# A change to a kernel

A Trainium2 kernel in raw Bass. Each change is traced through the code before it is run; then its result is given, and at the end why.

## The inputs

From the reference program:

~~~python
D_MODEL = 1024
BATCH = 1
SEQ = 512
DEPTH = 2
HEAD_DIM = 64
ROPE_DIMS = HEAD_DIM // 4
ROPE_THETA = 500000.0
Q_BLOCK = 128
CONV_W = 3
CONV_WIDTH = 512
DIFF_HEADS = 4
DIFF_V_DIM = 2 * HEAD_DIM
NSA_HEADS = 8
NSA_GROUPS = 2
NSA_HPG = NSA_HEADS // NSA_GROUPS
CMP_BLOCK = 32
CMP_STRIDE = 16
SEL_BLOCK = 64
SEL_TOPK = 16
N_LOCAL_SEL = 2
WINDOW = 512
PHI_HIDDEN = 128
BRANCH_WIDTH = 512
N_BRANCHES = 3
D_FF = 2816
ALPHA = (2 * DEPTH) ** 0.25
BETA = (8 * DEPTH) ** -0.25
LN_EPS = 1e-5
NEG = -1e30
BIG = 1e30
COL_SIZES = (CONV_WIDTH, CONV_WIDTH, CONV_WIDTH,
             DIFF_HEADS * 2 * HEAD_DIM, DIFF_HEADS * 2 * HEAD_DIM, DIFF_HEADS * DIFF_V_DIM,
             NSA_HEADS * HEAD_DIM, 6 * NSA_GROUPS * HEAD_DIM, N_BRANCHES * NSA_HEADS,
             N_BRANCHES * D_MODEL)
D_IN = sum(COL_SIZES)
SPLIT_POINTS = tuple(int(c) for c in np.cumsum(COL_SIZES)[:-1])
N_MIXERS = 2
N_A_LAYERS = (DEPTH + 1) // 2
N_B_LAYERS = DEPTH // 2
RMS_EPS = 1e-6
def setup_inputs(seed=0):
    out = dict(first_inputs(seed))
    for name, value in second_inputs(seed + 1).items():
        if name != "x":
            out[name + "_2"] = value
    return out
def setup_inputs(seed=0):
    import zlib
    import numpy as np
    out = dict(_drawn_inputs(seed))
    spreads = {}
    factors = {'diff_lambda': 2.957,
     'diff_subln': 6.569,
     'ffn_conv_b': 3.234,
     'a_gate_b_2': 8.0,
     'b_w1_2': 8.0,
     'b_w2_2': 8.0,
     'b_a0_2': 3.055,
     'b_a1_2': 3.023,
     'b_a2_2': 3.154,
     'b_gn_b_2': 8.0,
     'nsa_cmp_pos': 4.416,
     'a_conv_b_2': 3.256,
     'a_b_out_2': 3.48}
    for name, (base, spread) in spreads.items():
        noise = np.random.default_rng([zlib.crc32(name.encode()), seed]).standard_normal(out[name].shape)
        drawn = base * np.exp(spread * noise) if base else spread * noise
        out[name] = __import__('jax').numpy.asarray(drawn.astype(out[name].dtype))
    for name, factor in factors.items():
        out[name] = (out[name] * factor).astype(out[name].dtype)
    return out
~~~

## The kernel

This version passes the check below. Parts that the changes do not touch are left out, as marked.

~~~python
import concourse.bass as bass
from concourse import mybir
from concourse.alu_op_type import AluOpType as ALU
from contextlib import ExitStack
import math
import numpy as np
F32 = mybir.dt.float32
F32R = mybir.dt.float32r
ACT = mybir.ActivationFunctionType
AXX = mybir.AxisListType.X
P = 128
S = 512
D = 1024
KT = D // P
ST = S // P
DEPTH = 2
HD = 64
# ... lines 18 to 24 left out
FT = DFF // P
# ... lines 26 to 28 left out
SCALE = HD ** -0.5
RING = 4
CHUNK = 8 * P
# ... lines 32 to 48 left out
ROPE_HALF = 8
VSG_N = 2 * P + 3 * NH
PCOL = {}
# ... lines 52 to 66 left out
MH, MT = 4, 2
MEM_TURNED = (6, 6, 6, 0)
K1_BANKS = (4, 6, 7, 5)
F2T = 4 * KT
# ... lines 71 to 79 left out
SUB = 32
# ... lines 81 to 83 left out
HALF = F2T // 2
C_HUP, C_HDN = HALF, 2 * KT
B_MV1 = C_MV // 2 + C_MQ
B_MO = C_MV + C_MQ
B_MFF = B_MO + C_MO
C_TAIL = B_MFF + 2 * (C_HUP + C_HDN)
# ... lines 90 to 100 left out
N_CHUNKS = B_TAIL1 + C_TAIL
SPLIT_RUNS = ((B_LRU, C_LRU_IN), (B_LRU_OUT, C_LRU_OUT + C_TAIL), (B_RWO, C_RWO + C_TAIL))
SPL = CPL - C_PHI
def n_split(c):
    if c < CPL:
        return c if c <= B_PHI else c - C_PHI
    return DEPTH * SPL + sum(min(max(c - b, 0), n) for b, n in SPLIT_RUNS)
# ... lines 108 to 152 left out
def build(nc, a, out, stop=None):
    ctx = ExitStack()
    with ctx:
# ... lines 156 to 159 left out
        ps = ctx.enter_context(nc.psum_tensor("ps", [P, 8, 512], F32))
# ... lines 161 to 171 left out
        X, XL = over("X", 0, KT), over("X_lo", 0, KT, F32R)
# ... lines 173 to 190 left out
        RS = sb("RS", [P, S])
# ... lines 192 to 199 left out
        N, NL = over("N", 56, KT), over("N_lo", 56, KT, F32R)
        ZL2 = over("Z_lo", 16, 28, F32R)
        HW, HL = over("H", 16, HALF), over("H_lo", 16, HALF, F32R)
        HR = over("H_hi", 16 + HALF, HALF, F32R)
        HRF = HR.bitcast(F32)
        PART = over("PART", 48, KT)
# ... lines 206 to 212 left out
        CST = sb("CST", [P, NCST])
        PAR = sb("PAR", [P, NPAR])
        H = sb("PHI", [P, 2, NG, NCMP])
# ... lines 216 to 219 left out
        AM = sb("AM", [P, 2, 4, 4])
# ... lines 221 to 223 left out
        def cst(name):
            c, n = CCOL[name]
            return CST[:, c:c + n]
# ... lines 227 to 230 left out
        used = sem("used")
# ... lines 232 to 236 left out
        out_done = sem("out_done")
# ... lines 238 to 262 left out
        w_hi, w_lo = sem("w_hi"), sem("w_lo")
# ... lines 264 to 344 left out
        def every_block(x):
            return x.rearrange("p (c s) -> p c s", s=32)[:, :, 0]
# ... lines 347 to 350 left out
        def par2(name, i=0, n=None):
            c, m = P2COL[name]
            return PAR2[:, c + i:c + (m if n is None else i + n)]
        def cst2(name, i=0, n=None):
            c, m = C2COL[name]
            return CST2[:, c + i:c + (m if n is None else i + n)]
        par2_in = sem("par2_in")
        cst2_in = sem("cst2_in")
        mem_in = sem("mem_in")
        xr2 = sem("xr2")
        t_ready = sem("t_ready")
        rms_sq, rms_var, rms_std, rms_inv, rms_fac = [sem(f"rms_{k}") for k in ("sq", "var", "std", "inv", "fac")]
        mem_y = sem("mem_y")
        out_add, in_add = sem("out_add"), sem("in_add")
        mup_s = sem("mup_s")
        OUT_BANK = {2: 5, 4: 0, 6: 5, 8: 5, 10: 0, 12: 5}
# ... lines 367 to 372 stand in the diff
        MSQ = Y[:, 0:4, :].rearrange("p t n -> p (t n)").rearrange("p (k s) -> p k s", k=KT)
        MSUM = Y[:, 4, 0:S2]
        MEM_FACTOR, MEM_FACTOR_T = SOLVE_TMP[:, 0:S2], MS[:, 0, 0:2]
        KEYS1 = Z[:, 24:28, :].rearrange("p k s -> p (k s)").rearrange("p (k s) -> p k s", k=KT)
        keys_moved = sem("keys_moved")
        lru_in = sem("lru_in")
        lru_dve = sem("lru_dve")
        LRU_CONV, LRU_Q, LRU_Y = 0, KT, 2 * KT
# ... lines 381 to 391 left out
        mup = sem("mup")
# ... lines 393 to 397 left out
        kk = {k: sem(f"kk_{k}") for k in ("sum", "root", "cast", "done")}
        cum = sem("cum")
        rw = {k: sem(f"rw_{k}") for k in (
            "lora_a", "g2", "exp", "hat", "gram", "ext", "cut", "out0", "out1", "in", "solved", "back", "diag", "r", "prod", "bonus", "bv", "bias",
# ... lines 402 to 409 left out
        def _(sp):
            for j in range(RING):
                sp.dma_start(ring[:, j, :], a["weights"][j]).then_inc(landed[j], 16)
                if j == 0:
                    for h in range(KT // 2):
                        two = slice(2 * h, 2 * h + 2)
                        sp.dma_start(X[:, two, :], a["x"][:, two, :]).then_inc(x_in[h], 16)
            sp.dma_start(CST[:], a["cst"]).then_inc(cst_in, 16)
            sp.dma_start(PAR2[:], a["par2"]).then_inc(par2_in, 16)
            def quads(first, end):
                with sp.Fori(first, end) as q:
                    for j in range(RING):
                        sp.wait_ge(used, q * RING + (j + 1 - RING))
                        sp.dma_start(ring[:, j, :], a["weights"][bass.ds(q * RING + j, 1)]
                                     .rearrange("a p c -> (a p) c")).then_inc(landed[j], 16)
            quads(1, B_RWO // RING)
            sp.wait_ge(rw["diag"], 2 * NC * 16)
            sp.wait_ge(rw["back"], 32)
            for c in range(NC):
                for h in range(2):
                    sp.dma_start(DIAG[c][h * HD:h * HD + HD, QU:2 * QU, :],
                                 D2[1, c // 2, :, h, c % 2 * CH:c % 2 * CH + CH].rearrange("n p t -> p n t")).then_inc(rw["diag"], 16)
            sp.wait_ge(rw["tok"], 6)
            for j in range(RING):
                sp.wait_ge(used, B_RWO - RING + j + 1)
                for part in range(4):
                    cols = slice(part * D // 4, part * D // 4 + D // 4)
                    if j or part:
                        sp.wait_ge(rw["back"], 32 + (3 * j + part) * 16)
# ... lines 439 to 449 stand in the diff
            def arrived(quad, j):
                pe.wait_ge(landed[j], quad * 16 + 16)
            def three(o, lh, ll, rh, rl, start, stop):
                mm(o, lh, rh, start=start, stop=False)
                mm(o, ll, rh, start=False, stop=False)
                return mm(o, lh, rl, start=False, stop=stop)
            def warm(bank, n, t=CST):
                for _ in range(n):
                    mm(ps[:, bank, :], cst("mean"), t[:, 0:S], start=True, stop=True)
# ... lines 459 to 462 left out
            def wh(j, k):
                return RH[:, j, k * P:k * P + P]
            def wl(j, k):
                return RL[:, j, k * P:k * P + P]
            def high_first(split, bank, hi, lo, rounded, at, ready, base, step=1, banks_free=None, lanes=RING - 1):
                def high(k, j):
                    pe.wait_ge(rounded, at + k + 1)
                    if k == 0:
                        pe.wait_ge(w_lo, split + (j + 1))
                        if banks_free is not None:
                            pe.wait_ge(banks_free[0], banks_free[1] + (j + 1))
                    mm(ps[:, bank + j, :], wh(j, k), tile(hi, k), start=k == 0, stop=False)
                    mm(ps[:, bank + j, :], wl(j, k), tile(hi, k), start=False, stop=False)
# ... lines 476 to 491 left out
            def first_quad(split, bank, hi, lo, ready, base, step=1, banks_free=None, lanes=RING - 1, before=None, skewed=False, late=None):
                def step_of(k, j):
                    pe.wait_ge(ready, base + step * (k + 1))
                    if k == 0:
                        if j == 2 and late is not None:
                            late()
                        pe.wait_ge(w_lo, split + (j + 1))
# ... lines 499 to 520 left out
            def product(split, j, bank, hi, lo, between={}):
                pe.wait_ge(w_lo, split + 1)
# ... lines 523 to 527 left out
            def tokens(split, j, part, n, bank=0):
                pe.wait_ge(w_lo, split + 1)
# ... lines 530 to 535 left out
            def shift(l, i):
                pe.wait_ge((x1pre, x2pre)[i], l * RING + RING + 1)
                mm(ps[:, 4, :], cst("mean"), X[:, 0, :], start=True, stop=True).then_inc(ln["sums"], 1)
# ... lines 539 to 547 left out
            def from_turned(bank):
                by = ps[:, bank, :].rearrange("p (b c s) -> p b c s", b=ST, s=32)
# ... lines 550 to 627 left out
            for l in range(DEPTH):
# ... lines 629 to 665 left out
                    ins = nc.tensor.transpose(ps[:, 6, kv * NB:kv * NB + NB], HB[:, kv, :], cst("ident")[0:NB, 0:NB])
# ... lines 667 to 690 left out
                        ins = nc.tensor.transpose(ps[0:NCMP, 4 + h // 4, (h % 4) * P:(h % 4) * P + P], CS[:, qi, h, :], cst("ident"))
# ... lines 692 to 698 left out
                for u in range(NU):
# ... lines 700 to 707 left out
                    if UNITS[u][0] == "diff":
                        between = {KT - 2: lambda: (turn(l, u, 0), turn(l, u, 1))}
                    else:
                        between = {KT - 3: lambda: (turn(l, u, 0), turn(l, u, 1)), KT - 2: lambda: (turn(l, u, 2), turn(l, u, 3))}
# ... lines 712 to 721 left out
                            ins = nc.tensor.transpose(ps[:, 4 + c, t * P:t * P + P], YB[:, t, c, :], cst("ident"))
                        ins.then_inc(ytr, 1)
                def branch(b, p, c):
                    pe.wait_ge(w_lo, W0 + (n_split(B_BR) + c + 1))
# ... lines 726 to 756 left out
                for i in range(2):
                    if i == 1:
                        shift(l, 1)
                    for n in range(4):
# ... lines 761 to 765 left out
                        for c in range(3):
                            f = 3 * n + c
                            pe.wait_ge(up_h, l * FT + min(8 * c + 8, FT) + 2)
                            pe.wait_ge(w_lo, W0 + (i * 12 + n_split(B_DOWN) + f + 1))
                            for k in range(8 * c, min(8 * c + 8, FT)):
                                if last and k == FT - 2:
                                    sums_of(l, 1, KT - 2)
                                ins = three(ps[:, n, :], wh(f % RING, k - 8 * c), wl(f % RING, k - 8 * c), FHR[:, k, :], FL[:, k, :],
# ... lines 774 to 776 left out
                warm(7, 1)
                spread(l, 1)
                warm(7, 2)
            def rms_out(i):
                pe.wait_ge(out_add, OUT_AT[i] * (KT - 2) + KT - 2)
                by_block(5, QS, True, False)
                pe.wait_ge(rms_sq, i * KT + KT)
                by_block(5, SQ2[(KT - 1) % 2], False, True).then_inc(rms_var, 1)
# ... lines 785 to 790 stand in the diff
                mm(ps[:, 5, 0:S2], cst("mean"), MSUM, start=True, stop=True)
                for t in range(2):
                    ins = mm(ps[:, 5, S2 + t:S2 + t + 1], MSUM[:, t * P:t * P + P], cst("mean")[:, 0:1], start=True, stop=True)
                ins.then_inc(rms_var, 1)
            def mem_keys(first, c, bank):
                arrived((first + c) // RING, c % RING)
                for k in range(KT):
                    ins = mm(ps[:, bank, (c % 2) * S2:(c % 2) * S2 + S2], w(c % RING, k), MN[:, k, :], start=(k == 0), stop=(k == KT - 1))
                ins.then_inc(used, 1)
            def gemm(first, tiles, hi, lo, free, base, src, bank=0, event=None, before=None, skewed=False, second=None, third=None, lanes=RING - 1, late=None):
                done = 0
                if src is not None:
                    if skewed:
                        first_quad(n_split(first), bank, hi, lo, src_lo, src, 1, (free, base), lanes, before, skewed, late)
                    else:
                        high_first(n_split(first), bank, hi, lo, src_hi, HI0 + src, src_lo, src, 1, (free, base), lanes)
                    done = 1
                if second is not None:
                    second()
                if event is not None:
                    other = (bank + RING) % 8
                    for j in range(RING):
                        if j == 1:
                            pe.wait_ge(in_add, IN_AT[event] + 1)
                            mm(ps[:, other + 3, :], cst("mean"), SQX[:, 0, :], start=True, stop=True).then_inc(rms_var, 1)
                        if j == 3:
                            pe.wait_ge(rms_std, event + 1)
                        product(n_split(first) + RING + j, j, other + j, hi, lo)
# ... lines 819 to 831 left out
            def tail(l):
# ... lines 833 to 836 left out
                def values(c):
                    half, j = c // RING, c % RING
                    pe.wait_ge(w_lo, n_split(B + c + half * C_MQ) + 1)
# ... lines 840 to 885 left out
                warm(4, 2)
# ... lines 887 to 891 left out
                    for kb in range(2):
                        ins = mm(ps[:, c % 4, :], MV[:, kb, c * P:c * P + P], Z[:, 16 + 2 * h + kb, :], start=(kb == 0), stop=(kb == 1))
                    ins.then_inc(m_o, 1)
                gemm(B + B_MO, C_MO, AH, YL, t_ready, l * 32 + 8, SRC[f"o{l}"], 4)
                rms_out(4 + 6 * l)
                warm(1, 1)
                rms_spread(4 + 6 * l)
                warm(2, 3)
# ... lines 900 to 920 stand in the diff
                pe.wait_ge(lru_dve, LRU_CONV + 4 * half + 4)
                arrived((B_LRU + C_LRU_IN + c) // RING, c)
                if c == 0:
                    pe.wait_ge(rms_std, 2)
                if c == 1:
                    pe.wait_ge(scaled, 4 + C_LRU_IN)
                if c >= 2:
                    pe.wait_ge(lru_gate, 4 * (c - 1))
# ... lines 929 to 938 left out
            warm(3, 3)
            gemm(B_LRU_OUT, C_LRU_OUT, AH, ZL2[:, 16:24, :], t_ready, 0, SRC["lru_out"], skewed=True)
            rms_out(2)
            tail(0)
            for c in range(C_MK):
                if c == 1:
                    rms_spread(6)
                if c == 4:
                    for n in range(KT):
                        pe.wait_ge(rms_sq, 7 * KT + n + 1)
                        ins = mm(ps[:, 0, :], cst("mean"), SQX[:, n, :], start=(n == 0), stop=(n == KT - 1))
                    ins.then_inc(rms_var, 1)
                if c == 6:
                    pe.wait_ge(rms_std, 7)
# ... lines 953 to 1034 left out
            pe.wait_ge(kk["root"], 2)
# ... lines 1036 to 1039 left out
            def diagonal_grams(n):
# ... lines 1041 to 1043 left out
                for c in range(NC):
                    own, t = slice(c % 2 * HD, c % 2 * HD + HD), slice(c * CH, c * CH + CH)
                    for h in range(2):
                        rows = slice(h * HD, h * HD + HD)
# ... lines 1048 to 1107 left out
                        ins = nc.tensor.transpose(dst, src[:, u % 2, i, c, :], cst("ident"))
# ... lines 1109 to 1188 left out
                    ins = nc.tensor.transpose(TURNED[:, i::QU // 2, :], YTOK[u % 2][:, 2 * i:2 * i + 2, :].rearrange("p e x -> p (e x)"), cst("ident"))
# ... lines 1190 to 1239 left out
        def _(act):
# ... lines 1241 to 1303 left out
            for l in range(DEPTH):
# ... lines 1305 to 1312 left out
                def pairs(g):
# ... lines 1314 to 1319 left out
                    for h in (0, HD):
                        for a in (0, ROPE_HALF):
                            src, dst = h + a, h + ROPE_HALF - a
# ... lines 1323 to 1367 left out
                def exps(u, m):
# ... lines 1369 to 1373 left out
                    ins = av(PROB[:, (u % 2) * 4 + m, 0:W], ps[:, m, 0:W], ACT.Exp, bias=AM[:, u % 2, 1, m:m + 1],
                             scale=SCALE, accum_out=AM[:, u % 2, 2, m:m + 1])
# ... lines 1376 to 1383 left out
                for u in range(NU):
# ... lines 1385 to 1407 left out
                    if U_SEL <= u < U_SEL + ST:
# ... lines 1409 to 1411 left out
                        av(SCR[:, t, :], YB[:, t].rearrange("p h d -> p (h d)"), ACT.Square).then_inc(yb_step, 1)
# ... lines 1413 to 1415 left out
                    if u == U_SEL + 8:
                        act.wait_ge(yb_step, l * 7 + 5)
                        av(MS[:, 1, :], MS[:, 0, :], ACT.Sqrt, bias=cst("eps"), scale=1.0 / P).then_inc(yb_step, 1)
# ... lines 1419 to 1421 left out
                def diff_high():
                    for c in range(4):
                        act.wait_ge(ytr, l * 4 + c + 1)
                        av(YH[4 + c], ps[:, 4 + c, :], ACT.Copy, scale=LAM[:, 2 * HD + 6:2 * HD + 7]).then_inc(y_hi, 1)
                def merged_high(*tiles):
                    for n in tiles:
                        act.wait_ge(mg, l * 24 + 4 + 16 + n + 1)
                        av(MR[n], M[n], ACT.Copy, scale=0.5).then_inc(y_hi, 1)
# ... lines 1430 to 1450 left out
                def up(i, first):
                    for e in range(2):
                        act.wait_ge(up_h, l * FT + i * 2 + (e + 1))
                        for v in range(2):
# ... lines 1455 to 1459 left out
                            av(T1[:, j, :], ps[:, j, :], ACT.Identity, bias=PAR[:, bass.ds(f + PCOL["up_b"][0], 1)],
                               scale=PAR[:, bass.ds(f + (PCOL["up_w"][0] + 2 * 2 * FT), 1)]).then_inc(up_a, 1)
# ... lines 1462 to 1478 left out
            def root_table():
                av(JUNK[:], par2("rms_eps"), ACT.Sqrt)
            def root(i, bank=5, cols=S):
                act.wait_ge(rms_var, i + 1)
                av(RS[:, 0:cols], ps[:, bank, 0:cols], ACT.Sqrt, bias=par2("rms_eps")).then_inc(rms_std, 1)
            def late_tiles(c):
                return () if c <= RING else range(2 * (c - RING - 1), 2 * (c - RING) + (c == KT)) if c <= KT else (c,)
            def split_in(residual, gain, first=0, end=KT + 1, slot_at=None):
                for n in range(first, end):
                    if slot_at is not None and n == slot_at[1]:
                        last_slot(slot_at[0])
                    if n < KT:
                        act.wait_ge(xr2, residual * KT + n + 1)
                        av(AH[:, n, :], X[:, n, :], ACT.Copy, scale=gain[:, n:n + 1]).then_inc(src_hi, 1)
                    if n >= 1:
                        av(SQX[:, n - 1, :], X[:, n - 1, :], ACT.Square).then_inc(rms_sq, 1)
            def gain(l, i):
                return par2("ln", (l * 6 + i) * KT, KT)
            def squared(i, n, src, **kw):
                if n >= 2:
                    act.wait_ge(out_add, OUT_AT[i] * (KT - 2) + max(1, n - 2))
                av(SQ2[n % 2], src, ACT.Square, **kw).then_inc(rms_sq, 1)
            def out_tiles(first, i, gain, bank=0, bias=None):
                for n in range(KT):
# ... lines 1503 to 1506 left out
                    if bias is None:
                        squared(i, n, o)
                        av(N[:, n, :], o, ACT.Copy, scale=gain[:, n:n + 1]).then_inc(t_ready, 1)
                    else:
                        squared(i, n, o, bias=par2(bias, n, 1))
                        av(N[:, n, :], o, ACT.Identity, scale=gain[:, n:n + 1], bias=GB[:, n:n + 1]).then_inc(t_ready, 1)
# ... lines 1513 to 1516 left out
            def copies(first, tiles, dst, at, done, func=ACT.Copy, cols=S, bias=None, bank=0, split=True, end=None):
                def quad(i):
                    for j in range(RING):
# ... lines 1520 to 1523 left out
                        av(dst[:, bass.ds(i * RING + (at + j), 1), :], ps[:, bank + j:bank + j + 1, 0:cols], func, **kw).then_inc(done, 1)
# ... lines 1525 to 1532 left out
            def tail(l):
# ... lines 1534 to 1537 left out
                def values_copied(half):
                    for t in range(2):
                        av(MV[:, t, half * 512:half * 512 + 512], ps[:, 6 - 2 * half + t, :], ACT.Copy,
                           scale=MEM_FACTOR_T[:, t:t + 1]).then_inc(mv, 1)
# ... lines 1542 to 1557 left out
                def exps(qi):
# ... lines 1559 to 1561 left out
                    for h in range(MH):
                        ins = av(MP[:, qi % 2, h, :], ps[:, 2 * (qi % 2) + h // 2, (h % 2) * S2:(h % 2) * S2 + S2], ACT.Exp,
                                 bias=AM[:, qi % 2, 1, h:h + 1], scale=(MT * P) ** -0.5, accum_out=AM[:, qi % 2, 2, h:h + 1])
# ... lines 1565 to 1588 left out
                out_tiles(B + B_MO, 4 + 6 * l, gain(l, 3), 4)
                split_in(2 + 3 * l, gain(l, 4), slot_at=((B + B_MFF) // RING, 5))
                for h in range(2):
                    U = B + B_MFF + h * (C_HUP + C_HDN)
                    def up_squares(i, *tiles):
                        for j in tiles:
                            act.wait_ge(mup_r, i * RING + (4 + l * F2T + h * HALF + j + 1))
                            t = bass.ds(i * RING + j, 1) if h else slice(i * RING + j, i * RING + j + 1)
                            av(HW[:, t, :], RELU[:, j:j + 1, :], ACT.Square)
                            av(HR[:, t, :], RELU[:, j:j + 1, :], ACT.Square).then_inc(mup_s, 1)
                    if h == 0:
                        for c in range(C_HUP):
                            if c == RING + 1:
                                root(5 + 6 * l, 3)
                            act.wait_ge(used, U + c + 1)
                            if c:
                                ahead((U + c) // RING, c % RING)
                            for n in late_tiles(c):
                                up_squares(n // RING, n % RING)
                    else:
                        with act.Fori(0, C_HUP // RING) as i:
                            for j in range(RING):
# ... lines 1611 to 1617 stand in the diff
                            n = c // 2
                            if h == 0:
                                av(PART[:, n, :], ps[:, n % 4, :], ACT.Copy).then_inc(t_ready, 1)
                            else:
                                if n == KT - 1:
                                    root_table()
# ... lines 1624 to 1630 stand in the diff
                    act.wait_ge(scaled, 4 + n + 1)
                    av(Z[:, n, :], Z[:, n, :], ACT.Gelu_apprx_tanh if n < KT else ACT.Identity, bias=par2("b_in", n, 1)).then_inc(lru_in, 1)
            for c in range(C_LRU_IN):
                if c == RING + 1:
                    root(0, 7)
                act.wait_ge(used, B_LRU + c + 1)
                if c:
                    ahead((B_LRU + c) // RING, c % RING, B_LRU + C_LRU_IN)
                lru_tiles(*late_tiles(c))
                if c == 1:
                    act.wait_ge(mem_in, 16)
                    av(MSQ, MN, ACT.Square).then_inc(rms_sq, KT)
                if c == 2:
                    act.wait_ge(rms_sq, 2 * KT)
                    for n in range(KT):
                        av(MN[:, n, :], MN[:, n, :], ACT.Copy, scale=par2("mem_norm", n, 1)).then_inc(mem_hi, 1)
# ... lines 1647 to 1649 left out
                if c == 10:
                    act.wait_ge(lru_rate, 1)
                    av(LRU[:, 1, :], LRU[:, 0, :], ACT.Exp, scale=-1.0).then_inc(lru_rate, 1)
# ... lines 1653 to 1655 left out
                if c == 13:
                    act.wait_ge(rms_var, 2)
                    av(MEM_FACTOR, ps[:, 5, 0:S2], ACT.Sqrt, bias=par2("rms_eps"))
                    av(MEM_FACTOR_T, ps[:, 5, S2:S2 + 2], ACT.Sqrt, bias=par2("rms_eps")).then_inc(rms_std, 1)
                    av(JUNK[:], par2("rms_eps"), ACT.Sigmoid)
            def lru_gates(c):
                act.wait_ge(used, B_LRU + C_LRU_IN + c + 1)
                for b in range(4):
                    n = (c // 2) * 4 + b
                    av((T if c % 2 else Y)[:, n, :], ps[:, 4 * ((c + 1) % 2) + b, :], ACT.Sigmoid,
                       bias=par2("gate_b", (c % 2) * KT + n, 1)).then_inc(lru_gate, 1)
# ... lines 1667 to 1671 left out
            for half in range(2):
# ... lines 1673 to 1676 left out
                for n in tiles:
                    av(Z[:, 8 + n, :], Y[:, n, :], ACT.Tanh, scale=LRU[:, 2, n:n + 1]).then_inc(lru_ea, 1)
# ... lines 1679 to 1681 left out
                for n in tiles:
                    av(N[:, n, :], Y[:, n, :], ACT.Exp, scale=LRU[:, 1, n:n + 1]).then_inc(lru_ea, 1)
                    av(Y[:, n, :], Y[:, n, :], ACT.Exp, scale=LRU[:, 3, n:n + 1]).then_inc(lru_ea, 1)
                if half:
                    lru_out_high(2, 3)
                for n in tiles:
                    act.wait_ge(lru_dve, KT + 8 * half + n % 4 + 1)
                    av(Z[:, 8 + n, :], Z[:, 8 + n, :], ACT.Sqrt).then_inc(lru_m, 1)
# ... lines 1690 to 1698 left out
            for n in range(KT):
                act.wait_ge(xr2, 3 * KT + n + 1)
                av(SQX[:, n, :], X[:, n, :], ACT.Square).then_inc(rms_sq, 1)
# ... lines 1702 to 1704 left out
            for n in range(KT):
# ... lines 1706 to 1709 left out
                av(VH[n], by_chunk(o), ACT.Square, scale=par2("k_k", n, 1)).then_inc(rkv, 1)
# ... lines 1711 to 1719 left out
            av(ROWS, ps[:, 7, 0:P], ACT.Sqrt).then_inc(kk["root"], 1)
            av(JUNK[:], par2("rms_eps"), ACT.Sigmoid)
            act.wait_ge(mix, 6 * KT)
            for n in range(KT):
                act.wait_ge(lora, 2 + n)
                av(N[:, n, :], ps[:, 1 + n % 3, :], ACT.Sigmoid, bias=par2("w0", n, 1)).then_inc(lw, 1)
# ... lines 1726 to 1729 left out
                av(BH[n], by_chunk(ps[:, 4 + n % 3, :]), ACT.Sigmoid, bias=par2("a0", n, 1)).then_inc(la, 1)
            def exps(n):
# ... lines 1732 to 1738 left out
                av(by_chunk(Y[:, 8 + n % 2, :]), BH[n], ACT.Identity, scale=par2("k_a", n, 1), bias=GB[:, n:n + 1]).then_inc(rw["exp"], 1)
# ... lines 1740 to 1743 left out
            def diagonal(n):
# ... lines 1745 to 1747 left out
                for h in range(2):
                    for b in range(P // SUB):
                        rows = slice(b * SUB, b * SUB + SUB)
# ... lines 1751 to 1784 left out
            def bias(n):
                act.wait_ge(rw["bv"], n + 1)
                av(N[:, n, :], N[:, n, :], ACT.Identity, bias=par2("gn_b", n, 1)).then_inc(rw["bias"], 1)
# ... lines 1788 to 1824 left out
            def output_squared(u):
                act.wait_ge(rw["center"], u + 1)
                av(YSQ, YTOK[u % 2], ACT.Square).then_inc(rw["sq"], 1)
# ... lines 1828 to 1874 left out
        def _(dve):
# ... lines 1876 to 2009 left out
            v.tensor_copy(MASK[:, 0:P], cst("ident"))
            v.tensor_copy(MASK[:, P:2 * P], cst("maskneg")).then_inc(const_r, 1)
            for l in range(DEPTH):
# ... lines 2013 to 2083 left out
                def compressed_maxima():
                    v.tensor_reduce(CM[:, 0, :], csf, AXX, ALU.max)
                    dve.drain()
                    tt(csf, csf, CM[:, 0, :].unsqueeze(2).to_broadcast([P, ST * NH, NCMP]), ALU.subtract).then_inc(cs_step, 1)
                def compressed_sums():
# ... lines 2089 to 2099 left out
                    tt(csf, csf, CM[:, 3, :].unsqueeze(2).to_broadcast([P, ST * NH, NCMP]), ALU.mult).then_inc(cs_step, 1)
# ... lines 2101 to 2192 left out
            def inverse_root(i, cols=S):
                dve.wait_ge(rms_std, i + 1)
                v.reciprocal(RS[:, 0:cols], RS[:, 0:cols])
                dve.drain()
            def add_square(i, n):
                dve.drain()
                dve.wait_ge(rms_sq, i * KT + n + 1)
                tt(QS, SQ2[0] if n == 1 else QS, SQ2[n % 2], ALU.add).then_inc(out_add, 1)
            def squares(i):
                for n in range(1, KT - 1):
                    add_square(i, n)
            def low_of(gain, base):
                def part(n):
                    dve.wait_ge(src_hi, HI0 + base + n + 1)
                    stt(NL[:, n, :], X[:, n, :], gain[:, n:n + 1], XHF[:, n, :], ALU.mult, ALU.subtract).then_inc(src_lo, 1)
                return part
            def residual(i, lo=None):
                dve.wait_ge(rms_std, i + 1)
                v.transpose(RS[:, P:2 * P], RS[:, 0:P])
                dve.drain()
                v.reciprocal(RS[:, 0:P // 32], every_block(RS[:, P:2 * P])).then_inc(rms_inv, 1)
                dve.wait_ge(rms_fac, OUT_AT[i] + 1)
                scaled_n = ps[:, SCALED_BANK[i], :]
                for t in range(KT + 1):
                    if t < KT:
                        dve.drain()
                        tt(scaled_n, N[:, t, :], ps[:, OUT_BANK[i], :], ALU.mult)
                    if t >= 1 and lo is not None:
                        lo(t - 1)
                    if t < KT:
# ... lines 2223 to 2240 stand in the diff
                    dve.wait_ge(rms_sq, i * KT + n + 1)
                    ins = tt(SQX[:, 0, :], SQX[:, 0, :], SQX[:, n, :], ALU.add)
                    if n < KT - 1:
                        dve.drain()
                ins.then_inc(in_add, 1)
            def remainders(lo, whole, base, first=0, end=KT):
                for n in range(first, end):
                    dve.wait_ge(src_hi, HI0 + base + n + 1)
                    remainder(lo[:, n, :], whole[:, n, :], XHF[:, n, :], src_lo)
            def gain(l, i):
                return par2("ln", (l * 6 + i) * KT, KT)
            def tail(l):
                B = B_TAIL0 if l == 0 else B_TAIL1
                residual(2 + 6 * l, low_of(gain(l, 2), SRC[f"q{l}"]))
                in_squares(3 + 6 * l)
                inverse_root(3 + 6 * l)
                for n in range(KT):
                    dve.wait_ge(used, B + RING + n + 1)
                    tt(Z[:, n, :], ps[:, n, :], RS[:], ALU.mult).then_inc(scaled, 1)
# ... lines 2260 to 2266 left out
                for qi in range(ST):
# ... lines 2268 to 2270 left out
                    v.reciprocal(AM[:, qi % 2, 3, :], AM[:, qi % 2, 2, :])
                    dve.drain()
                    p = MP[:, qi % 2]
                    tt(p, p, AM[:, qi % 2, 3, :].unsqueeze(2).to_broadcast([P, MH, S2]), ALU.mult).then_inc(m_p, 1)
# ... lines 2275 to 2278 left out
                residual(4 + 6 * l, low_of(gain(l, 4), SRC[f"up{l}"]))
                last = n_split(B + B_MFF) + RING - 1
                dve.wait_ge(w_hi, last + 1)
                dve.wait_ge(w_lo, last)
                remainder(RL[:, RING - 1, :], ring[:, RING - 1, :], RH[:, RING - 1, :].bitcast(F32), w_lo)
                in_squares(5 + 6 * l)
                inverse_root(5 + 6 * l)
                for h in range(2):
                    U = B + B_MFF + h * (C_HUP + C_HDN)
                    def up(i, bank):
                        for j in range(RING):
                            dve.wait_ge(used, i * RING + (U + j + 1))
                            stt(RELU[:, j, :], ps[:, bank + j, :], 0.0, RS[:], ALU.max, ALU.mult).then_inc(mup_r, 1)
                            t = bass.ds(i * RING + j, 1) if h else slice(i * RING + j, i * RING + j + 1)
                            dve.wait_ge(mup_s, i * RING + (l * F2T + h * HALF + j + 1))
                            remainder(HL[:, t, :], HW[:, t, :], HRF[:, t, :], mup)
                    if h == 0:
                        for i in range(C_HUP // RING):
                            up(i, 0 if i == 1 else RING)
# ... lines 2298 to 2309 stand in the diff
            def lru_scaled(*tiles):
                for n in tiles:
                    dve.wait_ge(used, B_LRU + n + 1)
                    tt(Z[:, n, :], ps[:, n if n < KT else n % RING, :], RS[:], ALU.mult).then_inc(scaled, 1)
            def mem_low(l):
                dve.wait_ge(mem_hi, KT + l + 1)
                remainder(MNL, MN, MNHF, mem_lo)
            def mem_keys(first, dst, bank):
                for i in range(C_MK // 2):
                    dve.wait_ge(used, first + 2 * i + 2)
                    tt(dst[:, 2 * i:2 * i + 2, :], ps[:, bank[i], :].rearrange("p (k s) -> p k s", k=2),
                       MEM_FACTOR.unsqueeze(1).to_broadcast([P, 2, S2]), ALU.mult).then_inc(mq, 1)
            lru_scaled(0, 1, 2, 3)
            dve.wait_ge(rms_sq, 2 * KT)
# ... lines 2324 to 2327 left out
            lam = par2("lam")
# ... lines 2329 to 2374 left out
            for half in range(2):
# ... lines 2376 to 2381 left out
                for n in tiles:
                    dve.wait_ge(lru_ea, 12 * half + 4 + 2 * (n % 4) + 1)
                    stt(Z[:, 8 + n, :], N[:, n, :], 1.0, Z[:, 8 + n, :], ALU.add, ALU.mult).then_inc(lru_dve, 1)
# ... lines 2385 to 2402 left out
            dve.wait_ge(rms_std, 2)
# ... lines 2404 to 2409 left out
            def mixed(m, mu, n):
                stt(MIX[m % 2][n], Y[:, n, :], par2("mu", mu * KT + n, 1), N[:, n, :], ALU.mult, ALU.add).then_inc(mix, 1)
# ... lines 2412 to 2442 left out
            dve.wait_ge(kk["root"], 1)
            ts(ROWS, ROWS, 1e-12, None, ALU.max)
            dve.drain()
            v.reciprocal(ROWS, ROWS).then_inc(kk["root"], 1)
# ... lines 2447 to 2464 left out
            def r_hat(n):
                dve.wait_ge(used, B_R + n + 1)
                tt(AR[:, 0, n, :], ps[:, (B_R + n) % 4, :], N[:, n, :], ALU.mult).then_inc(rw["r"], 1)
# ... lines 2468 to 2470 left out
                stt(by_chunk(TMP[n % 2]), by_chunk(AR[:, 0, n, :]), par2("r_k", n, 1), KH[n], ALU.mult, ALU.mult).then_inc(rw["prod"], 1)
            def bonus_value(n):
                dve.wait_ge(rkv, 4 + KT + n + 1)
                dve.wait_ge(rw["bonus"], n + 1)
                tt(by_chunk(N[:, n, :]), VH[n], by_chunk(ps[:, 4 + n % 2, :]), ALU.mult).then_inc(rw["bv"], 1)
            def solve(i, first, end):
                m = SOLVE[:, i]
                for s in range(first, end):
# ... lines 2479 to 2481 left out
                    rows, cols = SUB - 1 - s, s + 1
# ... lines 2483 to 2503 left out
            def masked(u, src, ready, mask, dst, done):
# ... lines 2505 to 2507 left out
                tt(B[dst].rearrange("p (b q) a t -> p b q (a t)", b=2), src.rearrange("p b (q x) -> p b q x", q=2), m, ALU.mult).then_inc(rw[done], 1)
# ... lines 2509 to 2526 left out
            def normed(u):
                y = YTOK[u % 2]
                dve.wait_ge(rw["root"], u + 1)
# ... lines 2530 to 2532 left out
            def gated(u):
                B, n0, t, c = unit(u)
                dve.wait_ge(rw["bias"], n0 + QU)
# ... lines 2536 to 2552 left out
            def state(u):
# ... lines 2554 to 2559 left out
                tt(B["sh"], st, MID[:, 2, n0:n0 + QU, c:c + 1].to_broadcast([P, QU, HD]), ALU.mult).then_inc(rw["sh"], 1)
# ... lines 2561 to 2567 left out
            for u in range(RU):
# ... lines 2569 to 2589 left out
                if U_WO < u < U_WO + RING:
                    j = u - U_WO - 1
                    dve.wait_ge(w_hi, n_split(B_RWO) + j + 1)
                    tt(RL[:, j, :], ring[:, j, :], RH[:, j, :].bitcast(F32), ALU.subtract).then_inc(w_lo, 1)
# ... lines 2594 to 2604 left out
        def _(pool):
            def remainder(split, j):
                pool.wait_ge(w_hi, split + 1)
                nc.gpsimd.tensor_tensor(RL[:, j, :], ring[:, j, :], RH[:, j, :].bitcast(F32), ALU.subtract).then_inc(w_lo, 1)
# ... lines 2609 to 2612 left out
            for l in range(DEPTH):
                W0 = l * SPL
                if l == 0:
                    remainder(0, 0)
                    pool.wait_ge(w_lo, RING - 1)
# ... lines 2618 to 2625 left out
            def but_last_slot(first, end, quad):
# ... lines 2627 to 2629 left out
                pool.wait_ge(w_lo, n_split(quad) + RING)
# ... lines 2631 to 2635 left out
            for n in range(KT):
                pool.wait_ge(rw["ext"], n + 1)
                d = STAGE[:, n % 2].rearrange("p c h t -> p (c h) t")
                nc.gpsimd.tensor_tensor(d, d, cst2("upper").unsqueeze(1).to_broadcast([P, 2 * RC, SUB]), ALU.mult).then_inc(rw["cut"], 1)
# ... lines 2640 to 2642 left out
            for u in range(RU):
# ... lines 2644 to 2649 left out
                nc.gpsimd.tensor_tensor(B["x0"], DIAG[c][:, n0:n0 + QU, :], cst2("lower").unsqueeze(1).to_broadcast([P, QU, SUB]),
# ... lines 2651 to 2657 left out
                    pool.drain()
                else:
                    pool.wait_ge(rw["ut"], u - 1)
                for b in range(P // SUB):
                    rows, at = slice(b * SUB, b * SUB + SUB), b % 2 * SUB
                    ins = nc.gpsimd.tensor_copy(B["xt"][rows, :, at:at + SUB], B["xd"][rows])
                ins.then_inc(rw["xtd"], 1)
                pool.wait_ge(rw["xtd"], u + 1)
# ... lines 2666 to 2674 stand in the diff
def _blocks(w, nk):
    t = _tiles(w)
    t = np.concatenate([t, np.zeros((t.shape[0], P, nk - t.shape[2], P), w.dtype)], axis=2) if nk > t.shape[2] else t
    return t.reshape(t.shape[0], P, nk * P)
def _rows(w):
    k, n = w.shape
    full = np.zeros((k, 512), w.dtype)
    full[:, :n] = w
# ... lines 2683 to 2720 left out
def second_weights(i):
    lin = lambda w: _chunks(_blocks(w, KT))
    zeros = lambda n: np.zeros((n, P, CHUNK), np.float32)
    def rows(w):
        return [_rows(w[:, h * 512:h * 512 + 512]) for h in range(2)]
    def tail(l):
        kv = i["c_w_kv_2"][l]
        up = lin(i["m_w_up_2"][l])
        down = _blocks(i["m_w_down_2"][l], F2T).reshape(KT, P, 2, 2, CHUNK).transpose(2, 0, 3, 1, 4).reshape(2, C_HDN, P, CHUNK)
# ... lines 2730 to 2802 left out
~~~

## The check

Each version is built for the chip and then run in the instruction-level simulator with its race detector on. The run must end, and the outputs must be finite and agree with the reference within bounds. A version can fail by a data race, a semaphore race, a deadlock, NaN or inf, wrong values, a read of memory that it has not written, or a refusal by the build. The simulator fills memory that was never written with NaN and refuses most reads of bytes that still belong to an earlier tile.

## Change 1, to the kernel above

~~~diff
--- before.py
+++ after.py
@@ -367,6 +367,10 @@
         SCALED_BANK = {2: 4, 4: 1, 6: 1, 8: 4, 10: 1, 12: 1}
         OUT_AT = {i: at for at, i in enumerate((2, 4, 6, 8, 10, 12))}
         IN_AT = {i: at for at, i in enumerate((0, 3, 5, 9, 11))}
+        TOKENS = [slice(h * S // 2, h * S // 2 + S // 2) for h in range(2)]
+        ROWS_OF = [slice(h * HD, h * HD + HD) for h in range(2)]
+        END_BANK = (3, 7)
+        END_FACTOR, END_SCRATCH = [ps[:, 4, TOKENS[0]], ps[:, 6, TOKENS[1]]], [ps[:, b, :].rearrange("p (n t) -> p n t", n=2) for b in (0, 1)]
         GB = sb("GB", [P, KT])
         SQ2, QS = [RELU[:, 0, :], RELU[:, 1, :]], RELU[:, 2, :]
         SQX = Z[:, 0:KT, :]
@@ -439,11 +443,14 @@
                     done = landed[j] if part == 3 else rw["back"]
                     sp.dma_start(ring[:, j, cols], a["weights"][B_RWO + j][:, cols]).then_inc(done, 16)
             quads(B_RWO // RING + 1, N_CHUNKS // RING)
-            for n in range(0, KT, 2):
-                sp.wait_ge(xr2, 6 * KT + n // 2 + 1)
-                sp.wait_ge(in_add, len(IN_AT) + n // 2 + 1)
-                sp.dma_start(out[:, n:n + 2, :], X[:, n:n + 2, :]).then_inc(out_done, 16)
-            sp.wait_ge(out_done, KT // 2 * 16)
+            for h in range(2):
+                for i, n in enumerate((0, 6, 4, 2)):
+                    if n in (0, 4):
+                        sp.wait_ge(xr2, 6 * KT + 2 * h + i // 2 + 1)
+                    else:
+                        sp.wait_ge(in_add, len(IN_AT) + 2 * h + i // 2 + 1)
+                    sp.dma_start(out[:, n:n + 2, TOKENS[h]], X[:, n:n + 2, TOKENS[h]]).then_inc(out_done, 16)
+            sp.wait_ge(out_done, 2 * KT // 2 * 16)
         @block.tensor
         def _(pe):
             mm = nc.tensor.matmul
@@ -785,6 +792,23 @@
             def rms_spread(i):
                 pe.wait_ge(rms_inv, OUT_AT[i] + 1)
                 from_turned(OUT_BANK[i]).then_inc(rms_fac, 1)
+            def end_sums(h):
+                blocks = range(2 * h, 2 * h + 2)
+                if h == 0:
+                    pe.wait_ge(out_add, OUT_AT[12] * (KT - 2) + KT - 2)
+                for b in blocks:
+                    mm(ps[b * 32:b * 32 + 32, 5, 0:P], cst("mean")[:, 0:32], QS[:, b * P:b * P + P], start=True, stop=False)
+                pe.wait_ge(rms_sq, 12 * KT + KT - 1 + h + 1)
+                for b in blocks:
+                    ins = mm(ps[b * 32:b * 32 + 32, 5, 0:P], cst("mean")[:, 0:32], SQ2[(KT - 1) % 2][:, b * P:b * P + P], start=False, stop=True)
+                ins.then_inc(rms_var, 1)
+            def end_spread(h):
+                pe.wait_ge(rms_inv, OUT_AT[12] + h + 1)
+                rows = ROWS_OF[h]
+                by = END_FACTOR[h].rearrange("p (b c s) -> p b c s", b=2, s=32)
+                for c in range(P // 32):
+                    ins = mm(by[:, :, c, :], RS[rows, c:c + 1].to_broadcast([HD, P]), cst("ident")[rows, rows], start=True, stop=True)
+                ins.then_inc(rms_fac, 1)
             def mem_squares():
                 pe.wait_ge(scaled, 4 + KT)
                 pe.wait_ge(mem_y, 1)
@@ -900,21 +924,42 @@
                 for h in range(2):
                     U = B + B_MFF + h * (C_HUP + C_HDN)
                     gemm(U, C_HUP, AH, NL, mup_r, l * F2T + h * HALF, SRC[f"up{l}"] if h == 0 else None, 4, 5 + 6 * l if h == 0 else None)
-                    with pe.Fori(0, 2) as i:
-                        for n in range(4):
-                            pe.wait_ge(t_ready, i * 4 + (l * 32 + 16 + h * KT + n + 1))
-                            for c in range(2):
-                                j = (2 * n + c) % RING
-                                pe.wait_ge(mup, l * F2T + h * HALF + 8 * c + 8)
-                                pe.wait_ge(w_lo, i * 8 + (n_split(U + C_HUP) + 2 * n + c + 1))
-                                for k in range(8):
-                                    ins = three(ps[:, n, :], wh(j, k), wl(j, k), HR[:, 8 * c + k, :], HL[:, 8 * c + k, :],
-                                                c == 0 and k == 0, c == 1 and k == 7)
-                                ins.then_inc(used, 1)
-                rms_out(6 + 6 * l)
-                if l == 1:
-                    warm(6, 3)
-                    rms_spread(6 + 6 * l)
+                    def down(i, n):
+                        pe.wait_ge(t_ready, i * 4 + (l * 32 + 16 + h * KT + n + 1))
+                        for c in range(2):
+                            j = (2 * n + c) % RING
+                            pe.wait_ge(mup, l * F2T + h * HALF + 8 * c + 8)
+                            pe.wait_ge(w_lo, i * 8 + (n_split(U + C_HUP) + 2 * n + c + 1))
+                            for k in range(8):
+                                ins = three(ps[:, n, :], wh(j, k), wl(j, k), HR[:, 8 * c + k, :], HL[:, 8 * c + k, :],
+                                            c == 0 and k == 0, c == 1 and k == 7)
+                            ins.then_inc(used, 1)
+                    if l == 0 or h == 0:
+                        with pe.Fori(0, 2) as i:
+                            for n in range(4):
+                                down(i, n)
+                    else:
+                        for n in range(KT - 1):
+                            down(n // 4, n % 4)
+                if l == 0:
+                    rms_out(6)
+                    return
+                pe.wait_ge(t_ready, l * 32 + 16 + KT + KT)
+                for t in range(2):
+                    for c in range(2):
+                        j = 2 + c
+                        pe.wait_ge(w_lo, n_split(U + C_HUP) + 14 + c + 1)
+                        for k in range(8):
+                            if t == 1 and (c, k) == (0, 4):
+                                end_sums(0)
+                            if t == 1 and (c, k) == (1, 1):
+                                end_spread(0)
+                            ins = three(ps[:, END_BANK[t], TOKENS[t]], wh(j, k), wl(j, k), HR[:, 8 * c + k, TOKENS[t]], HL[:, 8 * c + k, TOKENS[t]],
+                                        c == 0 and k == 0, c == 1 and k == 7)
+                    ins.then_inc(used, 1)
+                end_sums(1)
+                warm(3, 1)
+                end_spread(1)
             gemm(B_LRU, C_LRU_IN, AH, NL, scaled, 0, SRC["lru_in"], 0, 0, third=mem_squares)
             for c in range(C_LRU_GATE):
                 half = c // 2
@@ -1611,7 +1656,7 @@
                                 act.wait_ge(used, i * RING + (U + j + 1))
                                 ahead(i + U // RING, j)
                                 up_squares(i, j)
-                    for c in range(C_HDN):
+                    for c in range(C_HDN - (2 if l == 1 and h == 1 else 0)):
                         act.wait_ge(used, U + C_HUP + c + 1)
                         ahead((U + C_HUP + c) // RING, c % RING, B + C_TAIL)
                         if c % 2:
@@ -1624,7 +1669,18 @@
                                 act.wait_ge(t_ready, 4 + l * 32 + 24 + n + 1)
                                 squared(6 + 6 * l, n, N[:, n, :])
                                 av(N[:, n, :], N[:, n, :], ACT.Copy, scale=gain(l, 5)[:, n:n + 1])
-                root(6 + 6 * l, 5, P)
+                if l == 0:
+                    root(6, 5, P)
+                    return
+                root_table()
+                act.wait_ge(out_add, OUT_AT[12] * (KT - 2) + KT - 3)
+                for t in range(2):
+                    act.wait_ge(t_ready, 4 + 32 + 24 + KT - 1 + t + 1)
+                    av(SQ2[(KT - 1) % 2][:, TOKENS[t]], N[:, KT - 1, TOKENS[t]], ACT.Square).then_inc(rms_sq, 1)
+                    av(N[:, KT - 1, TOKENS[t]], N[:, KT - 1, TOKENS[t]], ACT.Copy, scale=gain(l, 5)[:, KT - 1:KT])
+                    act.wait_ge(rms_var, 12 + t + 1)
+                    rows = ROWS_OF[t]
+                    av(RS[rows, 0:P], ps[rows, 5, 0:P], ACT.Sqrt, bias=par2("rms_eps")[rows]).then_inc(rms_std, 1)
             act.dma_start(MN, a["mem"]).then_inc(mem_in, 16)
             def lru_tiles(*tiles):
                 for n in tiles:
@@ -2223,18 +2279,30 @@
                         dve.drain()
                         tt(X[:, t, :], X[:, t, :], scaled_n, ALU.add).then_inc(xr2, 1)
                 dve.drain()
-            def last_residual(i):
-                dve.wait_ge(rms_std, i + 1)
-                v.transpose(RS[:, P:2 * P], RS[:, 0:P])
+            def end_inverse(h):
+                rows = ROWS_OF[h]
+                dve.wait_ge(rms_std, 12 + h + 1)
+                v.transpose(RS[rows, P:2 * P], RS[rows, 0:P])
                 dve.drain()
-                v.reciprocal(RS[:, 0:P // 32], every_block(RS[:, P:2 * P])).then_inc(rms_inv, 1)
-                dve.wait_ge(rms_fac, OUT_AT[i] + 1)
-                for t in range(0, KT, 2):
-                    scaled_n = ps[:, SCALED_BANK[i] + t // 2 % 2 * 2, :]
-                    tt(N[:, t, :], N[:, t, :], ps[:, OUT_BANK[i], :], ALU.mult).then_inc(out_add, 1)
-                    tt(scaled_n, N[:, t + 1, :], ps[:, OUT_BANK[i], :], ALU.mult)
-                    dve.drain()
-                    tt(X[:, t + 1, :], X[:, t + 1, :], scaled_n, ALU.add).then_inc(xr2, 1)
+                v.reciprocal(RS[rows, 0:P // 32], every_block(RS[:, P:2 * P])[rows]).then_inc(rms_inv, 1)
+            def end_residual(h, between=None):
+                t = TOKENS[h]
+                dve.wait_ge(rms_fac, OUT_AT[12] + h + 1)
+                factor = END_FACTOR[h].unsqueeze(1).to_broadcast([P, 2, S // 2])
+                def scaled_to(dst, n):
+                    return tt(dst, N[:, n:n + 2, t], factor, ALU.mult)
+                def added(i, n):
+                    x = X[:, n:n + 2, t]
+                    tt(x, x, END_SCRATCH[i], ALU.add).then_inc(xr2, 1)
+                scaled_to(N[:, 6:8, t], 6).then_inc(out_add, 1)
+                scaled_to(END_SCRATCH[0], 0)
+                scaled_to(N[:, 2:4, t], 2).then_inc(out_add, 1)
+                scaled_to(END_SCRATCH[1], 4)
+                if between is not None:
+                    between()
+                dve.drain()
+                added(0, 0)
+                added(1, 4)
                 dve.drain()
             def in_squares(i):
                 for n in range(1, KT):
@@ -2298,12 +2366,23 @@
                     else:
                         with dve.Fori(0, C_HUP // RING) as i:
                             up(i, RING)
-                for n in range(KT):
+                for n in range(KT if l == 0 else KT - 1):
                     dve.wait_ge(used, B + C_TAIL - C_HDN + 2 * n + 2)
                     tt(N[:, n, :], PART[:, n, :], ps[:, n % 4, :], ALU.add).then_inc(t_ready, 1)
                     if n >= 2:
                         add_square(6 + 6 * l, n - 1)
-                residual(6) if l == 0 else last_residual(12)
+                if l == 0:
+                    residual(6)
+                    return
+                add_square(12, KT - 2)
+                def last_sum(h):
+                    dve.wait_ge(used, N_CHUNKS - 2 + h + 1)
+                    tt(N[:, KT - 1, TOKENS[h]], PART[:, KT - 1, TOKENS[h]], ps[:, END_BANK[h], TOKENS[h]], ALU.add).then_inc(t_ready, 1)
+                last_sum(0)
+                end_inverse(0)
+                end_residual(0, lambda: last_sum(1))
+                end_inverse(1)
+                end_residual(1)
             tt(GB[:], par2("b_out"), gain(0, 1), ALU.mult)
             in_squares(0)
             inverse_root(0)
@@ -2666,9 +2745,11 @@
             first, n = SPLIT_RUNS[2]
             remainder(n_split(first) + RING - 1, RING - 1)
             but_last_slot(first + RING, first + n, B_TAIL1 + B_MFF)
-            for t in range(0, KT, 2):
-                pool.wait_ge(out_add, len(OUT_AT) * (KT - 2) + t // 2 + 1)
-                nc.gpsimd.tensor_tensor(X[:, t, :], X[:, t, :], N[:, t, :], ALU.add).then_inc(in_add, 1)
+            for h in range(2):
+                for i, n in enumerate((6, 2)):
+                    pool.wait_ge(out_add, OUT_AT[12] * (KT - 2) + KT - 2 + 2 * h + i + 1)
+                    x = X[:, n:n + 2, TOKENS[h]]
+                    nc.gpsimd.tensor_tensor(x, x, N[:, n:n + 2, TOKENS[h]], ALU.add).then_inc(in_add, 1)
 def _tiles(w):
     k, n = w.shape
     return w.reshape(k // P, P, n // P, P).transpose(2, 1, 0, 3)
~~~

### Trace

**Step 1. Hunks in order.**
- Names: `TOKENS` (0:256, 256:512), `ROWS_OF` (0:64, 64:128), `END_BANK` (3,7), `END_FACTOR` (bank 4 low half, bank 6 high half), `END_SCRATCH` (banks 0, 1).
- SP: eight half-token stores, gated by `xr2` and `in_add`.
- PE: `end_sums` (bank 5, `out_add`, `rms_sq`, `rms_var`) and `end_spread` (`rms_inv`, `rms_fac`).
- PE tail: `down` is unrolled for l=1, h=1. Tile 7 is split by tokens into banks 3 and 7.
- ACT: two fewer turns of the last loop, then half squares, half gain copies and half roots.
- DVE: `end_inverse`, `end_residual`, `last_sum`.
- Pool: two-tile half adds on X.

**Step 2. Is tile 7 fed correctly?** `down(n // 4, n % 4)` runs n=0..6. The old loop at i=1, n=3 used j=(6+c)%4=2,3, waited for `w_lo` at n_split+8+6+c+1, and waited for `t_ready` at 4+32+16+8+3+1=64. The new code uses j=2+c, n_split+14+c+1, and 32+16+8+8=64. All three agree. The `mup` wait for 64 was already met by `down` with c=1, so HR and HL are complete.

**Step 3. Are banks 3 and 7 free?** Entering h=1, `t_ready` is 60. The DVE sums for tiles 0..3 raise it to 64, so bank 3 has been read. Bank 7 was last read by DVE's `up(i, RING)`, and the `mup` increments come after those reads. The same wait frees banks 4, 5 and 6. The t=0 group starts and stops in bank 3 before t=1 opens bank 7. `end_sums(0)` and `end_spread(0)` cut into the bank 7 group but write banks 5 and 4, so their `start=True` clears no bits of bank 7.

**Step 4. `used`.** Tiles 0..6 leave N_CHUNKS-2. Each token half adds one. `last_sum(0)` waits for N_CHUNKS-1 and `last_sum(1)` for N_CHUNKS. DVE reads bank 3 while PE writes bank 7. No collision there.

**Step 5. Sum of squares.** The DVE loop n=0..6 calls `add_square` for 1..5, giving `out_add`=35. The extra call for 6 waits for `rms_sq` 103 (ACT squares 0..6) and gives 36. Before overwriting SQ2[1], ACT waits for 30+5=35, which is the read of tile 5's square from the same slot. The half squares give 104 and 105; `end_sums(h)` waits for 96+7+h+1=104 and 105. `end_sums(0)` waits for 36 for QS, and `end_sums(1)` inherits that.

**Step 6. Written bits in bank 5.** Block b writes partitions 32b..32b+31, one quadrant each, start then accumulate. As the Trainium skill's PSUM page measures it, the clear covers the bank by the quadrants written, so b=0 and b=1 do not disturb each other, nor do h=0 and h=1. Could PE write bank 5 for h=1 while ACT reads rows 0:64? `rms_sq` 105 comes from an ACT instruction behind the first root on the strict FIFO, and the quadrants differ as well.

**Step 7. Spread arithmetic.** Row 32b+x, column 32c+s holds token 128b+32c+s. The 32×32 block transpose puts it at row 32b+s, column 32c+x; `every_block` takes x=0, so RS[32b+s, c] is that token's inverse. The matmul has K=64, stationary [64,128] broadcast, and moving ident[rows, rows] with 64 columns. Output `by[:, :, c, :]` is 2×32=64 columns. For h=1 the local b equals the global b-2. All four matmuls of one half use one row tile, and the halves write different banks (4, 6), so two row tiles never meet in one bank.

**Step 8. Circular wait?** last_sum(0) → `t_ready` 68 → ACT square 104 → PE `rms_var` 13 → ACT `rms_std` 13 → DVE `rms_inv` 6 → PE `rms_fac` 6 → DVE `end_residual(0)`. PE then ends its group and gives `used`=N_CHUNKS. `last_sum(1)` gives 69, ACT 105, PE 14, ACT 14, DVE 7, PE 7. ACT's waits for t=0 are 4+32+24+7+1=68 and for t=1 69. The PE waits at (0,4) and (1,1) depend only on work needing `used` N_CHUNKS-1. The chain runs to its end.

**Step 9. N ordering.** DVE reads N after ACT's unsignalled gain copy. That copy stands before the Sqrt that raises `rms_std` on ACT's FIFO, and `end_inverse(h)` waits for 13+h. `last_sum(1)` writes only N[:,7,256:512], while Pool may be reading 0:256. Disjoint.

**Step 10. RS.** For h=0, DVE uses rows 0:64 while ACT later writes rows 64:128. A drain separates transpose and reciprocal. PE reads after `rms_inv`. The older readers of RS, DVE's `up`, finished before `mup` 64, on which PE's sums depend.

**Step 11. DVE operands.** `scaled_to` has one SBUF and one PSUM input; `added` has X from SBUF and scratch from PSUM. Neither has two PSUM inputs, and the outputs are fp32. Scratch banks 0 and 1 last held tiles 4 and 5, already read by DVE; PE does not return to them. The drain before `added` orders write and read, and the trailing drain protects scratch reuse in the second half.

**Step 12. `warm(3, 1)`.** It overwrites all of bank 3 after `end_sums(1)`. That waited for `rms_sq` 105, behind `last_sum(1)`, behind the DVE read of bank 3.

**Step 13. Outputs.** `out_add` goes 37 (tiles 6,7), 38 (2,3), then 39, 40. Pool waits 36+2h+i+1 in order (6,2). `in_add` goes 6..9; SP waits 5+2h+i//2+1 for n=6 (i=1) and n=2 (i=3). `xr2` 49..52 matches n=0 and n=4. Each X tile and half is updated once. Eight DMAs add 128, and 2*8//2*16=128.

**Step 14. Skipped ACT turns.** c=14 and 15 called `ahead(..., B + C_TAIL)`. Its body is left out. These chunks sit in the last quad, whose next quad lies beyond that end, so nothing printed shows a lost split. `root_table` still runs before the first Sqrt.

**Step 15. Weighing.** No fault stands. The riskiest new access is the bank 5 read by ACT beside the second half's sums, closed by `rms_sq` 105. The forecast is that the version passes, with residual doubt over the hidden helpers.

Verdict before the run: it passes the check (chance of passing: 87 in 100).

### Result

The version passed the check. It also gave the right result on a Trainium2 chip.

## Why change 1 passed

A near version failed with a data race:

~~~text
PsumBankConflict: PSUM bank conflict (core 0): DVE READ(ps) and the earlier PE WRITE(ps) both use PSUM bank 3, partitions 0-31, and nothing orders them: the earlier instruction is PE instruction #15891 and engine DVE is only synchronized with PE instructions through #15879.
Prior Instruction I-15826 :  PE Matmult out=[dt.float32@ps_set+1792:[[4096, 128], [1, 256]]] in=[dt.float32r@H_lo_87_set+1792:[[8192, 128], [1, 256]], dt.float32r@rounded_r_50_set+2432:[[4096, 128], [1, 128]]] start_tensor_calc=False stop_tensor_calc=False tile_size=(128, 128) tile_position=(0, 0) 
[cut]
~~~

From that version to this one:

~~~diff
--- before.py
+++ after.py
@@ -370,4 +370,5 @@
         TOKENS = [slice(h * S // 2, h * S // 2 + S // 2) for h in range(2)]
         ROWS_OF = [slice(h * HD, h * HD + HD) for h in range(2)]
+        END_BANK = (3, 7)
         END_FACTOR, END_SCRATCH = [ps[:, 4, TOKENS[0]], ps[:, 6, TOKENS[1]]], [ps[:, b, :].rearrange("p (n t) -> p n t", n=2) for b in (0, 1)]
         GB = sb("GB", [P, KT])
@@ -954,9 +955,9 @@
                             if t == 1 and (c, k) == (1, 1):
                                 end_spread(0)
-                            ins = three(ps[:, 3, TOKENS[t]], wh(j, k), wl(j, k), HR[:, 8 * c + k, TOKENS[t]], HL[:, 8 * c + k, TOKENS[t]],
+                            ins = three(ps[:, END_BANK[t], TOKENS[t]], wh(j, k), wl(j, k), HR[:, 8 * c + k, TOKENS[t]], HL[:, 8 * c + k, TOKENS[t]],
                                         c == 0 and k == 0, c == 1 and k == 7)
                     ins.then_inc(used, 1)
                 end_sums(1)
-                warm(7, 1)
+                warm(3, 1)
                 end_spread(1)
             gemm(B_LRU, C_LRU_IN, AH, NL, scaled, 0, SRC["lru_in"], 0, 0, third=mem_squares)
@@ -2377,5 +2378,5 @@
                 def last_sum(h):
                     dve.wait_ge(used, N_CHUNKS - 2 + h + 1)
-                    tt(N[:, KT - 1, TOKENS[h]], PART[:, KT - 1, TOKENS[h]], ps[:, 3, TOKENS[h]], ALU.add).then_inc(t_ready, 1)
+                    tt(N[:, KT - 1, TOKENS[h]], PART[:, KT - 1, TOKENS[h]], ps[:, END_BANK[h], TOKENS[h]], ALU.add).then_inc(t_ready, 1)
                 last_sum(0)
                 end_inverse(0)
~~~

The easiest place to break is the overlap in tile 7: DVE reads the first token half while PE still multiplies the second. `END_BANK = (3, 7)` keeps the two apart. `last_sum(0)` waits for `used` at N_CHUNKS - 1, raised only by the last matmul of half 0, and reads bank 3. PE writes half 1 in bank 7.

In the near version both halves used `ps[:, 3, TOKENS[t]]`. The printed matmul writes `ps_set+1792`, which is 3 * 512 + 256: bank 3, second half. Its operand offsets, 1792 and 2432, fit c = 0, k = 3, t = 1. DVE was synchronized only through #15879, likely the end of half 0, so nothing ordered its read after PE #15891. Different columns do not help. The rule is in the message and on the Trainium skill's PSUM page: two engines need an order per bank and 32-partition quadrant.

`warm(3, 1)` then rewrites bank 3. `end_sums(1)` before it waits for `rms_sq` 105, which follows `last_sum(1)` and so the read in `last_sum(0)`. The near version's `warm(7, 1)` became `warm(3, 1)`; in bank 7 it would stand behind the same wait, since `rms_sq` 105 also follows the read of bank 7 in `last_sum(1)`.

Bank 7 is free beforehand: `mup` 64 follows DVE's last `up` reads. The factors lie in banks 4 and 6, so the two row tiles of `end_spread` never write one bank; PE writes factor 1 only after `rms_inv` 7, which DVE raises after `end_residual(0)`.

The trace in hindsight. The forecast was right. Step 4 decided it, with step 3 for the entry and step 12 for `warm(3, 1)`. One reason in it is false, in step 6 and again in step 15: `rms_sq` 105 does not close the bank 5 access, because `end_sums(1)` issues its two `QS` matmuls before that wait. What orders them behind ACT's read of rows 0:64 is `end_spread(0)`, earlier on PE, which waits for `rms_inv` 6 and so for `rms_std` 13; the differing quadrants, which step 6 also names, hold as well. Recounted: `out_add` 35 then 36; `rms_sq` 103, 104, 105; `t_ready` 64, 68, 69; `rms_std` 13, 14; `rms_inv` 6, 7; `xr2` 49 to 52; `in_add` 6 to 9; stores 8 * 16 = 128.

Step 15 names bank 5 as the riskiest access, while the near run shows the tile 7 bank pair to be where an earlier form failed; step 4 had closed that pair. Step 14 rested on the left-out body of `ahead`; the passing run settles that doubt and the one over hidden helpers for this kernel.

To carry over. When a matmul tile is split by columns so that another engine reads the first part while TensorE computes the second, check that the parts lie in different PSUM banks, and that each later write to either bank, a warming matmul included, waits behind the read.
